# Two modulated layers: attention, convolution, RWKV mixing and product-key expert retrieval

A Trainium2 kernel in raw Bass, and a series of changes to it. Each change is traced through the code, then its result is given.

Each of DEPTH = 2 layers runs as one pass of a loop on all five engines, and the sync engine streams weight blocks of 2048 floats per partition into the four slots of `ring`, held back by `used`. The tensor engine multiplies into PSUM banks, ACT and the vector engine empty them, and Pool does side work such as rope sums, masks and one-hot rows. Late in a layer a routing loop builds one-hot rows in `hot`, multiplies them into gate maps `C`, and stores these to `gates_dram`, whose rows a last loop over 128 key chunks loads back. Counting semaphores order each producer and consumer, `Stages.meet` is a four-engine barrier on `stage`, and much of the memory is a shared region `R` with overlapping views. At a layer's end Pool clears the semaphores listed in `cleared` and releases the other engines through `layer_go`.

## The inputs

The reference program's inputs, by name, type and shape:

~~~text
x: float32 [1, 256, 1024]
c: float32 [1, 1024]
positions: int32 [1, 256]
w_ada: float32 [2, 1024, 6144]
b_ada: float32 [2, 6144]
norm1_g: float32 [2, 1024]
w_in: float32 [2, 1024, 11520]
lam_q1: float32 [2, 64]
lam_k1: float32 [2, 64]
lam_q2: float32 [2, 64]
lam_k2: float32 [2, 64]
att_head_g: float32 [2, 8, 128]
w_att_o: float32 [2, 1024, 1024]
conv_w: float32 [2, 31, 1024]
conv_b: float32 [2, 1024]
conv_ln_g: float32 [2, 1024]
conv_ln_b: float32 [2, 1024]
w_conv_o: float32 [2, 1024, 1024]
rwkv_mu: float32 [2, 3328]
rwkv_w0: float32 [2, 1024]
rwkv_w2: float32 [2, 64, 1024]
rwkv_a0: float32 [2, 1024]
rwkv_a2: float32 [2, 64, 1024]
rwkv_g2: float32 [2, 128, 1024]
rwkv_k_k: float32 [2, 1024]
rwkv_k_a: float32 [2, 1024]
rwkv_r_k: float32 [2, 16, 64]
rwkv_gn_g: float32 [2, 1024]
rwkv_gn_b: float32 [2, 1024]
w_rwkv_o: float32 [2, 1024, 1024]
w_out: float32 [2, 1024, 1024]
norm2_g: float32 [2, 1024]
peer_w_q: float32 [2, 1024, 2048]
peer_key1: float32 [2, 128, 128]
peer_key2: float32 [2, 128, 128]
peer_u: float32 [2, 16384, 1024]
peer_v: float32 [2, 16384, 1024]
final_g: float32 [1024]
~~~

## The kernel

This version passes the check below. Parts that the changes do not touch are left out, as marked.

~~~python
from contextlib import ExitStack
import concourse.bass as bass
from concourse import mybir
import numpy as np
P = 128
T = 256
D = 1024
KD = D // P
TT = T // P
DEPTH = 2
H = 8
RH = 16
HN = 64
TAPS = 31
KEYS = 128
EPS = 1e-6
LN_EPS = 1e-5
GN_EPS = 64e-5
DECAY = float(np.exp(-0.5))
N_ADA, N_Z, N_O = 6 * D // T, 45, 4
ADA = 0
Z = ADA + N_ADA
Z_CONV, Z_RWKV, Z_QK, Z_V, Z_GATE = Z, Z + 8, Z + 21, Z + 29, Z + 33
ATT_O = Z + N_Z
CONV_O = ATT_O + N_O
LORA = CONV_O + N_O
RWKV_O = LORA + 1
W_OUT = RWKV_O + N_O
W_Q = W_OUT + N_O
PEER = W_Q + H * 2 * P // T
CHUNKS = KEYS
BLOCKS = PEER + CHUNKS
SLOTS = 4
BLK = KD * T
PRM = {}
# ... lines 36 to 41 left out
N_PRM = _n
CST = {}
# ... lines 44 to 48 left out
N_CST = _n
LEVELS = 7
GRP = 8
EARLY = 16
VEC_ROWS = ((0,), (0, 1))
def constants():
    c = np.zeros((P, N_CST), np.float32)
    def put(name, a):
        c[:, CST[name][0]:CST[name][1]] = a
# ... lines 58 to 71 left out
def two_pi_parts():
    parts, rest = [], 2.0 * np.pi
    for bits in (7, 11, 30):
        e = 2.0 ** (np.floor(np.log2(rest)) - bits)
        p = np.floor(rest / e) * e
        parts.append(float(p))
        rest -= p
    return parts
class Chain:
    def __init__(self, eng, sem):
        self.eng, self.sem, self.n = eng, sem, 0
    def join(self, ins):
        self.n += 1
        ins.then_inc(self.sem, 1)
        self.eng.wait_ge(self.sem, self.n)
def build(nc, stream, prm_dram, cst_dram, pos_dram, c_dram, fg_dram, x_dram, out_dram, dbg=None):
    F32, F32R, I32, U32 = mybir.dt.float32, mybir.dt.float32r, mybir.dt.int32, mybir.dt.uint32
    ACT, ALU = mybir.ActivationFunctionType, mybir.AluOpType
    X = mybir.AxisListType.X
    with ExitStack() as ctx:
        def sb(name, shape, dt=F32):
            return ctx.enter_context(nc.sbuf_tensor(name, shape, dt))
        def sem(name):
            return ctx.enter_context(nc.semaphore(name))
        region_at = -(-nc.sbuf_base // 32) * 32
        R = sb("region", [P, 32768])
        ring = sb("ring", [P, SLOTS, BLK])
        xT = sb("xT", [P, KD, T])
        hT = sb("hT", [P, KD, T])
        cst = sb("cst", [P, N_CST])
        prm = sb("prm", [P, N_PRM])
        cos2 = sb("cos2", [P, 2, T])
        sin2 = sb("sin2", [P, 2, T])
# ... lines 105 to 111 left out
        ps = ctx.enter_context(nc.psum_tensor("ps", [P, 8, 512], F32))
        def K(name):
            return cst[:, CST[name][0]:CST[name][1]]
        def V(name, i=None):
            a, b = PRM[name]
            return prm[:, a:b] if i is None else prm[:, a + i:a + i + 1]
        def view(off, *shape):
            n = int(np.prod(shape))
            ap = R[:, off:off + n]
            if len(shape) == 1:
                return ap
            names = "abcd"[:len(shape)]
            return ap.rearrange(f"p ({' '.join(names)}) -> p {' '.join(names)}", **{k: s for k, s in zip(names, shape)})
# ... lines 125 to 145 left out
        AR = view(23040, KD, TT, 2, P)
# ... lines 147 to 154 left out
        XY = view(18944, GRP, 2, P)
# ... lines 156 to 170 left out
        seli = view(11520, TT * H, 16)
        ab = view(11776, 2, T)
        abf = view(12288, 2, T)
        i12 = view(12800, TT, 3, P)
        eq = view(16384, 2, T, 16)
        C = [view(16384 * tt, KEYS, P) for tt in range(TT)]
        hot = sb("hot", [P, 2, 8, P])
        act_s = hot[:, 0, :, :].rearrange("p a c -> p (a c)").rearrange("p (n t) -> p n t", n=4)
        act_w = hot[:, 1, :, :].rearrange("p a c -> p (a c)").rearrange("p (n t) -> p n t", n=4)
        def peer(name, off, *shape, dt=F32R):
            return nc.alloc_sbuf_tensor_at(name, [P, *shape], dt, offset=region_at + 4 * off)
        h_hi, h_lo = peer("h_hi", 0, KD, T), peer("h_lo", 2048, KD, T)
        u_hi, u_lo = peer("u_hi", 4096, 2, D), peer("u_lo", 6144, 2, D)
        v_hi, v_lo = peer("v_hi", 8192, 4, D), peer("v_lo", 12288, 4, D)
        w_hi, w_lo = peer("w_hi", 16384, 2, T), peer("w_lo", 16896, 2, T)
        c_row = peer("c_row", 17408, 4, T, dt=F32)
        gates_dram = nc.dram_tensor("gate_rows", (KEYS, P, T), F32, kind="Internal").ap()
        c_row1 = view(4096, D)
        ada_prod = view(5120, 8, D)
        ada_acc = sb("ada_acc", [P, 8])
        stag = sb("stag", [P, 3, 16])
        zero = sb("zero", [P, P])
        landed = [sem(f"block_landed{s}") for s in range(SLOTS)]
        used = sem("block_used")
        bank_read = [sem(f"bank_read{b}") for b in range(4)]
        pe_ch, act_ch, dve_ch, pool_ch = sem("pe_own"), sem("act_own"), sem("dve_own"), sem("pool_own")
        prm_in = sem("prm_landed")
        stage = sem("stage_done")
        names = ("squares", "sumsq", "root", "h_ready", "ada_sum", "zraw_read", "glu_ready", "rope_added",
                 "scores", "scores_read", "masked", "probs", "maps", "maps_T", "maps_T_copied", "att_out", "att_out_copied",
                 "head_ss", "head_root", "proj", "lora_mm", "lora_read", "tok_T", "tok_T_copied", "pairs_mm", "pairs_masked",
                 "z1_mm", "z1_copied", "ct_ready", "dxy_mm", "dxy_added", "rhs_mm", "rhs_copied", "u_mm", "u_copied",
                 "y_mm", "y_copied", "s_mm", "s_copied", "key_mm", "key_read", "route_T", "route_copied",
                 "hot_ready", "gates_mm", "gates_copied", "s_ready", "s_gelu", "w_ready", "acc_ready",
                 "red_mm", "kk_root", "zeroed", "lam_sum", "lam_exp",
                 "att_squares", "conv_act", "lora_act", "gn_squares", "ln_squares", "bonus_prod", "rwkv_out", "merged_ready", "normed",
                 "ln_affine", "decay_sums", "decays", "centred", "top_shifted", "top_exp", "route_ready", "staged",
                 "c_silu", "row_hot", "pool_steps", "half_stored", "first_stored", "rest_stored", "u_hi", "u_lo", "v_hi", "w_raw", "w_hi", "w_split", "mixed", "h_split")
        S = {n: sem(n) for n in names}
        layer_done, layer_go, seen = sem("layer_done"), sem("layer_go"), sem("layer_seen")
        cst_in, first, stored, dbg_s = sem("cst_landed"), sem("first_steps"), sem("stored"), sem("dbg_s")
        c_in = sem("c_landed")
        row_in = [sem(f"gate_row_landed{i}") for i in range(4)]
        cleared = [c_in, *row_in, *landed, used, *bank_read, pe_ch, act_ch, dve_ch, pool_ch, prm_in, stage, *S.values()]
        block = ctx.enter_context(nc.Block())
        def gi(n):
            return n - Z if n < LORA else n - Z - 1
        def bank(n):
            return gi(n) % 4
        def bank_wait(eng, n):
            if gi(n) // 4:
                eng.wait_ge(bank_read[bank(n)], gi(n) // 4)
        def was_read(eng, n):
            eng.wait_ge(bank_read[bank(n)], gi(n) // 4 + 1)
        def pair(n):
            return ps[:, bank(n), :].rearrange("p (a t) -> p a t", a=2)
        def gate_blocks(u, place):
            if place == 0:
                return [Z_GATE + (u if u < 4 else 4 + 2 * (u - 4))]
            return [Z_GATE + 5 + 2 * (u - 4)] if u >= 4 else []
        class Stages:
            def __init__(self, eng):
                self.eng, self.k = eng, 0
            def meet(self):
                self.k += 1
                self.eng.drain().then_inc(stage, 1)
                self.eng.wait_ge(stage, 4 * self.k)
        def layer_end(eng, l, clears=False):
            if not clears:
                eng.drain().then_inc(layer_done, 1)
                eng.wait_ge(layer_go, l + 1)
                eng.sem_inc(seen, 1)
            else:
                eng.drain()
                eng.wait_ge(layer_done, l * 4 + 4)
                eng.sem_inc(seen, 1)
                for s in cleared:
                    eng.sem_clear(s)
                eng.sem_inc(layer_go, 1)
        @block.sync
        def _(sp):
# ... lines 252 to 255 left out
            with sp.Fori(0, DEPTH) as l:
                sp.dma_start(prm[:, :], prm_dram[l]).then_inc(prm_in, 16)
                sp.dma_start(c_row1, c_dram).then_inc(c_in, 16)
                for n in range(SLOTS):
                    sp.dma_start(ring[:, n, :], stream[l * BLOCKS + n]).then_inc(landed[n], 16)
                with sp.Fori(1, BLOCKS // SLOTS) as g:
                    for j in range(SLOTS):
                        sp.wait_ge(used, g * SLOTS + (j - SLOTS + 1))
                        sp.dma_start(ring[:, j, :], stream[l * BLOCKS + g * SLOTS + j]).then_inc(landed[j], 16)
                for n in range(BLOCKS // SLOTS * SLOTS, BLOCKS):
                    sp.wait_ge(used, n - SLOTS + 1)
                    sp.dma_start(ring[:, n % SLOTS, :], stream[l * BLOCKS + n]).then_inc(landed[n % SLOTS], 16)
                layer_end(sp, l)
            sp.wait_ge(S["normed"], 1)
            sp.dma_start(out_dram, hT[:, :, :]).then_inc(stored, 16)
            sp.wait_ge(stored, 16)
        @block.tensor
        def _(pe):
            mm = nc.tensor.matmul
            def arrived(n):
                pe.wait_ge(landed[n % SLOTS], 16 * (n // SLOTS + 1))
            def project(n, src, token_major=False):
                arrived(n)
                bank_wait(pe, n)
                w, o = blk[n % SLOTS], pair(n)
                for a in range(2):
                    for k in range(KD):
                        if token_major:
                            ins = mm(o[:, a, :], src[:, k, a * P:(a + 1) * P], w[:, k, :], start=k == 0, stop=k == KD - 1)
                        else:
                            ins = mm(o[:, a, :], w[:, k, a * P:(a + 1) * P], src[:, k, :], start=k == 0, stop=k == KD - 1)
                ins.then_inc(used, 1)
            def norm_sum(count):
                pe.wait_ge(S["squares"], count)
                for k in range(KD):
                    ins = mm(ps[:, 4, 0:T], ones, sqx[:, k, :], start=k == 0, stop=k == KD - 1)
                ins.then_inc(S["sumsq"], 1)
            def head_sums(src, w):
                for k in range(KD):
                    ins = mm(ps[:, 4 + k // 2, (k % 2) * T:(k % 2 + 1) * T], w, src[:, k, :], start=True, stop=True)
                ins.then_inc(S["red_mm"], 1)
            def total_sum(src):
                for k in range(KD):
                    ins = mm(ps[:, 4, 0:T], ones, src[:, k, :], start=k == 0, stop=k == KD - 1)
                ins.then_inc(S["red_mm"], 1)
            pe.wait_ge(cst_in, 64)
            with pe.Fori(0, DEPTH) as l:
                st = Stages(pe)
                norm_sum(1)
                pe.wait_ge(S["h_ready"], 1)
                for n in range(Z, Z_GATE):
                    project(n, hT, token_major=n >= Z_V)
                st.meet()
                for u in range(8):
                    tt, b = u // 4, u % 4
                    nk = P * (tt + 1)
                    if u:
                        pe.wait_ge(S["att_out_copied"], u)
# ... lines 314 to 352 left out
                for m in range(4):
                    if m:
                        pe.wait_ge(S["lora_read"], m)
                    for a in range(2):
# ... lines 357 to 360 left out
                        ins = mm(ps[:, 6, o], lw[:, 1, cols], rw[:, 25, :], start=True, stop=True)
                    ins.then_inc(S["lora_mm"] if m < 3 else used, 1)
                st.meet()
                head_sums(yT, head_ones)
# ... lines 365 to 459 left out
                def key_scores(h):
                    was_read(pe, W_Q + h)
                    if h >= 4:
                        pe.wait_ge(S["key_read"], h - 3)
                    for tt in range(TT):
                        for c in range(2):
                            kT = prm[:, PRM["keys"][0] + c * KEYS:PRM["keys"][0] + (c + 1) * KEYS]
                            ins = mm(ps[:, 4 + h % 4, (2 * tt + c) * P:(2 * tt + c + 1) * P], q2[:, 2 * h + c, tt * P:(tt + 1) * P], kT,
                                     start=True, stop=True)
                    ins.then_inc(S["key_mm"], 1)
# ... lines 470 to 477 left out
                        ins = nc.tensor.transpose(ps[:, tt, j * P:(j + 1) * P], i12[:, tt, j, :], ident)
                ins.then_inc(S["route_T"], 1)
                st.meet()
                with pe.Fori(0, T // 16) as g:
                    for q in range(4):
                        pe.wait_ge(S["hot_ready"], g * 4 + (q + 1))
                        pe.wait_ge(S["row_hot"], g * 4 + (q + 2))
                        pe.wait_ge(S["gates_copied"], g * 4 + (q + 1))
                        for t in range(4):
                            s = (4 * q + t) % 8
                            ins = mm(ps[:, q, t * P:(t + 1) * P], hot[:, 1, s, :], hot[:, 0, s, :], start=True, stop=True)
                        ins.then_inc(S["gates_mm"], 1)
                st.meet()
                for b in range(4):
                    mm(ps[:, 4 + b, :], zero[:, :], K("pair_mask"), start=True, stop=False, skip_group_check=True)
                pe.wait_ge(S["h_split"], 1)
                def scores(c, g=0):
                    pe.wait_ge(S["u_lo"], 4 * g + (c + 1))
                    if c >= 4:
                        pe.wait_ge(S["s_gelu"], 4 * g + (c - 3))
                    for k in range(KD):
                        uh, ul = (u[:, c % 2, k * P:(k + 1) * P] for u in (u_hi, u_lo))
                        for i, (x, y) in enumerate(((uh, h_hi), (uh, h_lo), (ul, h_hi))):
                            ins = mm(ps[:, c % 4, 0:T], x, y[:, k, :], start=k == 0 and i == 0, stop=k == KD - 1 and i == 2)
                    ins.then_inc(S["s_ready"], 1)
                def mix(c, g=0):
                    pe.wait_ge(used, 4 * g + (PEER + c + 1))
                    pe.wait_ge(S["w_split"], 4 * g + (c + 1))
                    for k in range(KD):
                        vh, vl = (v[:, c % 4, k * P:(k + 1) * P] for v in (v_hi, v_lo))
                        for x, y in ((vh, w_hi), (vh, w_lo), (vl, w_hi)):
                            ins = mm(ps[:, 4 + k // 2, (k % 2) * T:(k % 2 + 1) * T], x, y[:, c % 2, :],
                                     start=False, stop=False, skip_group_check=True)
                    ins.then_inc(S["mixed"], 1)
                scores(0)
                scores(1)
# ... lines 514 to 529 left out
        def _(act):
            A = nc.scalar.activation
            def norm_root(count):
                A(sqx, xT[:, :, :], ACT.Square).then_inc(S["squares"], 1)
                act.wait_ge(S["sumsq"], count)
                A(rstd[:, :], ps[:, 4, 0:T], ACT.Sqrt, bias=eps[0], scale=1.0 / D).then_inc(S["root"], 1)
# ... lines 536 to 539 left out
            with act.Fori(0, DEPTH) as l:
                st, ch = Stages(act), Chain(act, act_ch)
                act.wait_ge(c_in, 16)
                A(c_row1, c_row1, ACT.Silu).then_inc(S["c_silu"], 1)
                norm_root(1)
                act.wait_ge(S["lam_sum"], 1)
                A(small[:, 102:104], small[:, 100:102], ACT.Exp).then_inc(S["lam_exp"], 1)
                act.wait_ge(S["h_ready"], 1)
                act.wait_ge(S["zeroed"], 1)
                for i in range(8):
                    n = Z_CONV + i
                    act.wait_ge(used, n + 1)
                    if i >= 2:
                        was_read(act, n - 2)
                    A(glu[:, i % 2, :], pair(n)[:, 1, :], ACT.Sigmoid).then_inc(S["glu_ready"], 1)
                for i in range(13):
                    n = Z_RWKV + i
                    act.wait_ge(used, n + 1)
                    if i >= 2:
                        act.wait_ge(S["zraw_read"], i - 1)
                    A(zraw[:, i % 2, :, 1:T + 1], pair(n), ACT.Copy).then_inc(bank_read[bank(n)], 1)
                for i in range(4):
                    n = Z_V + i
                    act.wait_ge(used, n + 1)
                    A(vtok[:, :, i * T:(i + 1) * T], pair(n), ACT.Copy).then_inc(bank_read[bank(n)], 1)
                st.meet()
                def gate(n):
                    i = n - Z_GATE
                    act.wait_ge(used, n + 1)
                    A(gates[:, 2 * i:2 * i + 2, :], pair(n), ACT.Sigmoid).then_inc(bank_read[bank(n)], 1)
                for u in range(8):
                    tt, b = u // 4, u % 4
# ... lines 572 to 582 left out
                    A(atT[:, :, 0:tt + 1, :], ps[:, 6:8, T:].rearrange("p j (k q) -> p j k q", k=2)[:, :, 0:tt + 1, :],
                      ACT.Copy).then_inc(S["maps_T_copied"], 1)
                    for n in gate_blocks(u, 1):
                        gate(n)
                    act.wait_ge(S["att_out"], u + 1)
                    A(ao[:, 2 * b:2 * b + 2, tt * P:(tt + 1) * P],
                      ps[:, 4, T:].rearrange("p (j q) -> p j q", j=2), ACT.Copy).then_inc(S["att_out_copied"], 1)
                st.meet()
                A(sqw, ao, ACT.Square).then_inc(S["att_squares"], 1)
# ... lines 592 to 600 left out
                A(rw[0:64, 24, :], rw[0:64, 24, :], ACT.Tanh)
                A(rw[:, 25, :], rw[:, 25, :], ACT.Sigmoid).then_inc(S["lora_act"], 1)
                for m in range(4):
                    if m < 3:
                        act.wait_ge(S["lora_mm"], m + 1)
                    else:
                        act.wait_ge(used, LORA + 1)
                    for a in range(2):
                        k = 2 * m + a
# ... lines 610 to 623 left out
                for u in range(8):
# ... lines 625 to 627 left out
                    else:
                        dst = (bt if u < 6 else kt)[:, (u % 2) * 512:(u % 2 + 1) * 512]
                    A(dst, ps[:, 4, :], ACT.Copy).then_inc(S["tok_T_copied"], 1)
                for g in range(4):
                    for lev in range(1, LEVELS):
# ... lines 633 to 636 left out
                    for tt in range(TT):
                        e = g * TT + tt
                        act.wait_ge(S["rhs_mm"], e + 1)
                        A(rhs_u[:, 0:4, :], ps[:, 6, 0:T].rearrange("p (s i) -> p s i", s=4), ACT.Copy).then_inc(S["rhs_copied"], 1)
                        act.wait_ge(S["u_mm"], e + 1)
                        A(uu[:, 0:4, :], ps[:, 7, 0:T].rearrange("p (s i) -> p s i", s=4), ACT.Copy).then_inc(S["u_copied"], 1)
                        act.wait_ge(S["y_mm"], e + 1)
                        A(yT[:, 2 * g:2 * g + 2, tt * P:(tt + 1) * P], ps[:, 6, 0:T].rearrange("p (s q) -> p s q", s=2),
                          ACT.Copy).then_inc(S["y_copied"], 1)
                st.meet()
                act.wait_ge(S["centred"], 1)
# ... lines 648 to 653 left out
                for h in range(H + 1):
                    if h < H:
                        n = W_Q + h
                        act.wait_ge(used, n + 1)
                        A(q2[:, 2 * h:2 * h + 2, :], pair(n), ACT.Copy).then_inc(bank_read[bank(n)], 1)
                    if h:
                        act.wait_ge(S["key_mm"], h)
                        A(scs[:, h - 1, :, :], ps[:, 4 + (h - 1) % 4, :].rearrange("p (a t) -> p a t", a=4), ACT.Copy).then_inc(S["key_read"], 1)
                act.wait_ge(S["top_shifted"], 1)
                A(top, top, ACT.Exp).then_inc(S["top_exp"], 1)
# ... lines 664 to 668 left out
                for tt in range(TT):
                    with act.Fori(0, P // 16) as g:
                        for q in range(4):
                            act.wait_ge(S["gates_mm"], g * 4 + (P // 4 * tt + q + 1))
                            A(C[tt][:, :, bass.ds(g * 16 + 4 * q, 4)], ps[:, q, :].rearrange("p (t i) -> p i t", t=4), ACT.Copy)\
                                .then_inc(S["gates_copied"], 1)
                    act.wait_ge(S["gates_copied"], 4 + P // 4 * (tt + 1))
                    to = gates_dram[:, :, tt * P:(tt + 1) * P].rearrange("i p t -> p i t")
                    if tt == 0:
                        act.dma_start(to, C[0]).then_inc(S["half_stored"], 16)
                    else:
                        act.dma_start(to[:, :EARLY], C[1][:, :EARLY]).then_inc(S["first_stored"], 16)
                        act.dma_start(to[:, EARLY:], C[1][:, EARLY:]).then_inc(S["rest_stored"], 16)
                act.wait_ge(S["half_stored"], 16)
                act.wait_ge(S["first_stored"], 16)
                st.meet()
                for c in range(2):
                    act.dma_start(c_row[:, c, :], gates_dram[c]).then_inc(row_in[c], 16)
                def split_hi(c, which, g=0):
                    slot = (PEER + c) % SLOTS
                    if which == "u":
                        act.wait_ge(landed[slot], 16 * g + 16 * ((PEER + c) // SLOTS + 1))
                        if c >= 2:
                            act.wait_ge(S["s_ready"], 4 * g + (c - 1))
                        A(u_hi[:, c % 2, :], ring[:, slot, 0:D], ACT.Copy).then_inc(S["u_hi"], 1)
                    else:
                        if c >= 4:
                            act.wait_ge(S["mixed"], 4 * g + (c - 3))
                        A(v_hi[:, c % 4, :], ring[:, slot, D:], ACT.Copy).then_inc(S["v_hi"], 1)
                def gelu(c, g=0, more=True):
                    if c >= 2:
                        act.wait_ge(S["w_split"], 4 * g + (c - 1))
                    if more:
                        i = (c + 2) % 4
                        act.dma_start(c_row[:, i, :], gates_dram[4 * g + (c + 2)]).then_inc(row_in[i], 16)
                    act.wait_ge(S["s_ready"], 4 * g + (c + 1))
                    A(act_s[:, c % 4, :], ps[:, c % 4, 0:T], ACT.Gelu).then_inc(S["s_gelu"], 1)
                def act_step(i, g=0):
                    if i + 1 >= 0:
                        gelu(i + 1, g, more=i + 3 < CHUNKS)
                    if i + 3 < CHUNKS:
                        split_hi(i + 3, "u", g)
                    if 0 <= i + 2 < CHUNKS:
                        split_hi(i + 2, "v", g)
                for i in range(-3, 2):
                    act_step(i)
                act.wait_ge(S["rest_stored"], 16)
                with act.Fori(0, CHUNKS // 4 - 2) as g:
                    for i in range(2, 6):
                        act_step(i, g)
                for i in range(CHUNKS - 6, CHUNKS - 1):
                    act_step(i)
                st.meet()
# ... lines 722 to 724 left out
        def _(dve):
            vec = nc.vector
            def modulate(which, shift, count, gains=None):
                dve.wait_ge(S["root"], count)
                ch.join(vec.reciprocal(rstd[:, :], rstd[:, :]))
                for k in range(KD):
                    g1 = gs[:, which, k:k + 1] if gains is None else gains[:, k:k + 1]
                    ins = vec.scalar_tensor_tensor(hT[:, k, :], xT[:, k, :], g1, rstd[:, :], ALU.mult, ALU.mult)
                if shift is None:
                    ins.then_inc(S["normed"], 1)
                    return
                ch.join(ins)
                for k in range(KD):
                    ins = vec.tensor_scalar(hT[:, k, :], hT[:, k, :], ada[:, shift + k:shift + k + 1], None, ALU.add)
                ins.then_inc(S["h_ready"], 1)
# ... lines 740 to 757 left out
            vec.tensor_copy(cos2[:, 1, :], cos2[:, 0, :])
            vec.tensor_scalar(sin2[:, 1, :], sin2[:, 0, :], -1.0, None, ALU.mult).then_inc(first, 1)
            dve.wait_ge(first, 3)
            with dve.Fori(0, DEPTH) as l:
# ... lines 762 to 766 left out
                vec.tensor_reduce(small[:, 100:102], prod, X, ALU.add).then_inc(S["lam_sum"], 1)
                dve.wait_ge(S["c_silu"], 1)
                with dve.Fori(0, N_ADA // SLOTS) as g:
                    for j in range(SLOTS):
                        dve.wait_ge(landed[j], 16 * g + 16)
                        for a in range(2):
                            ins = vec.tensor_tensor_reduce(ada_prod[:, 2 * j + a], ring[:, j, a * D:(a + 1) * D], c_row1, 1.0, 0.0, ALU.mult, ALU.add,
                                                           ada_acc[:, 2 * j + a:2 * j + a + 1])
                        ins.then_inc(used, 1)
                    dve.wait_ge(used, g * SLOTS + SLOTS)
                    vec.tensor_tensor(ada[:, bass.ds(g * 8, 8)], ada_acc[:, :], prm[:, bass.ds(g * 8, 8)], ALU.add)\
                        .then_inc(S["ada_sum"], 1)
                    dve.wait_ge(S["ada_sum"], g + 1)
                for w in range(2):
                    vec.scalar_tensor_tensor(gs[:, w, :], ada[:, 24 * w + 8:24 * w + 16], 1.0, V("norm1_g" if w == 0 else "norm2_g"),
                                             ALU.add, ALU.mult)
                    ins = vec.tensor_scalar(gate1[:, w, :], ada[:, 24 * w + 16:24 * w + 24], 1.0, None, ALU.add)
                ch.join(ins)
                modulate(0, 0, 1)
                dve.wait_ge(S["h_ready"], 1)
                dve.wait_ge(S["zeroed"], 1)
                for i in range(8):
                    n = Z_CONV + i
                    dve.wait_ge(S["glu_ready"], i + 1)
                    vec.tensor_tensor(upad[:, i, TAPS - 1:], pair(n)[:, 0, :], glu[:, i % 2, :], ALU.mult)\
                        .then_inc(bank_read[bank(n)], 1)
                def taps(a, b):
                    for tap in range(a, b):
                        for k in range(KD):
                            if tap == 0:
                                ins = vec.tensor_scalar(cy[:, k, :], upad[:, k, 0:T], V("conv_w", k), V("conv_b", k), ALU.mult, ALU.add)
                            else:
                                ins = vec.scalar_tensor_tensor(cy[:, k, :], upad[:, k, tap:tap + T], V("conv_w", tap * KD + k),
                                                               cy[:, k, :], ALU.mult, ALU.add)
                        ch.join(ins)
                was_read(dve, Z_CONV + 6)
                was_read(dve, Z_CONV + 7)
                for i in range(13):
# ... lines 805 to 809 left out
                    for a in range(2):
                        ins = vec.scalar_tensor_tensor(out[:, a, :], out[:, a, :], V("mu", 2 * i + a), z[:, a, 1:T + 1], ALU.mult, ALU.add)
                    ins.then_inc(S["zraw_read"], 1)
                    taps(TAPS * i // 21, TAPS * (i + 1) // 21)
                for i in range(8):
                    n = Z_QK + i
                    dve.wait_ge(used, n + 1)
                    if i >= 2:
                        dve.wait_ge(S["rope_added"], i - 1)
                    vec.tensor_tensor(ropet[:, i % 2, 0, :, :], pair(n), cos2[:, :, :], ALU.mult)
                    vec.tensor_tensor(ropet[:, i % 2, 1, :, :], pair(n), sin2[:, :, :], ALU.mult).then_inc(bank_read[bank(n)], 1)
                    taps(TAPS * (13 + i) // 21, TAPS * (14 + i) // 21)
                st.meet()
# ... lines 823 to 862 left out
                for i in range(4):
                    n = ATT_O + i
                    dve.wait_ge(used, n + 1)
                    vec.tensor_tensor(merged[:, 2 * i:2 * i + 2, :], pair(n), gates[:, 2 * i:2 * i + 2, :], ALU.mult)\
                        .then_inc(bank_read[bank(n)], 1)
# ... lines 868 to 984 left out
                for i in range(4):
                    n = W_OUT + i
                    dve.wait_ge(used, n + 1)
                    for a in range(2):
                        k = 2 * i + a
                        ins = vec.scalar_tensor_tensor(xT[:, k, :], pair(n)[:, a, :], gate1[:, 0, k:k + 1], xT[:, k, :], ALU.mult, ALU.add)
                    ins.then_inc(bank_read[bank(n)], 1)
                st.meet()
                modulate(1, 24, 4)
# ... lines 994 to 1030 left out
                def by_group(a):
                    return a.rearrange("p (m o) -> p m o", o=1).broadcast_to([P, TT * H, 16])
                ch.join(vec.tensor_copy(small[:, 40:56], top[:, :, 0]))
                vec.tensor_tensor(top, top, by_group(small[:, 40:56]), ALU.subtract).then_inc(S["top_shifted"], 1)
                abu, sf = ab.bitcast(U32), selu.rearrange("p m k -> p (m k)")
                vec.tensor_copy(tif, tiu)
# ... lines 1037 to 1052 left out
                dve.wait_ge(S["top_exp"], 1)
                ch.join(vec.tensor_reduce(small[:, 56:72], top, X, ALU.add))
                ch.join(vec.reciprocal(small[:, 56:72], small[:, 56:72]))
                vec.tensor_tensor(i12[:, :, 2, :].rearrange("p t (h k) -> p t h k", h=H), top.rearrange("p (t h) k -> p t h k", t=TT),
                                  by_group(small[:, 56:72]).rearrange("p (t h) k -> p t h k", t=TT), ALU.mult).then_inc(S["route_ready"], 1)
                st.meet()
                with dve.Fori(0, T // 16) as g:
                    dve.wait_ge(S["row_hot"], g * 4 + 1)
                    vec.tensor_copy(stag[:, :, :], route[:, :, bass.ds(g * 16, 16)]).then_inc(S["staged"], 1)
                    dve.wait_ge(S["staged"], g + 1)
                    for q in range(4):
                        dve.wait_ge(S["gates_copied"], g * 4 + (q + 3))
                        for t in range(4):
                            u = 4 * q + t
                            if t in VEC_ROWS[q % 2]:
                                vec.tensor_scalar(hot[:, 1, u % 8, :], K("iota"), stag[:, 1, u:u + 1], None, ALU.is_equal)
                            ins = vec.tensor_scalar(hot[:, 0, u % 8, :], K("iota"), stag[:, 0, u:u + 1], stag[:, 2, u:u + 1],
                                                    ALU.is_equal, ALU.mult)
                        ins.then_inc(S["hot_ready"], 1)
                    dve.wait_ge(S["hot_ready"], g * 4 + 4)
                dve.wait_ge(S["half_stored"], 16)
                ch.join(vec.tensor_copy(h_hi[:, :, :], hT[:, :, :]))
                vec.tensor_tensor(h_lo[:, :, :], hT[:, :, :], h_hi[:, :, :].bitcast(F32), ALU.subtract).then_inc(S["h_split"], 1)
                st.meet()
                def split_lo(c, which, g=0):
                    slot = (PEER + c) % SLOTS
                    if which == "u":
                        dve.wait_ge(S["u_hi"], 4 * g + (c + 1))
                        vec.tensor_tensor(u_lo[:, c % 2, :], ring[:, slot, 0:D], u_hi[:, c % 2, :].bitcast(F32), ALU.subtract)\
                            .then_inc(S["u_lo"], 1)
                    else:
                        dve.wait_ge(S["v_hi"], 4 * g + (c + 1))
                        vec.tensor_tensor(v_lo[:, c % 4, :], ring[:, slot, D:], v_hi[:, c % 4, :].bitcast(F32), ALU.subtract)\
                            .then_inc(used, 1)
                def weigh(c, g=0):
                    dve.wait_ge(row_in[c % 4], 16 * g + 16 * (c // 4 + 1))
                    dve.wait_ge(S["s_gelu"], 4 * g + (c + 1))
                    w = act_w[:, c % 2, :]
                    vec.tensor_tensor(w, act_s[:, c % 4, :], c_row[:, c % 4, :], ALU.mult).then_inc(S["w_raw"], 1)
                    if c >= 2:
                        dve.wait_ge(S["mixed"], 4 * g + (c - 1))
                    dve.wait_ge(S["w_raw"], 4 * g + (c + 1))
                    vec.tensor_copy(w_hi[:, c % 2, :], w).then_inc(S["w_hi"], 1)
                    dve.wait_ge(S["w_hi"], 4 * g + (c + 1))
                    vec.tensor_tensor(w_lo[:, c % 2, :], w, w_hi[:, c % 2, :].bitcast(F32), ALU.subtract).then_inc(S["w_split"], 1)
                def dve_step(i, g=0):
                    if i + 1 >= 0:
                        weigh(i + 1, g)
                    if i + 3 < CHUNKS:
                        split_lo(i + 3, "u", g)
                    if 0 <= i + 2 < CHUNKS:
                        split_lo(i + 2, "v", g)
# ... lines 1105 to 1121 left out
        def _(pool):
            gp = nc.gpsimd
            with pool.Fori(0, DEPTH) as l:
                st = Stages(pool)
                pool.wait_ge(S["h_ready"], 1)
                gp.memset(zraw[:, :, :, 0:1], 0.0)
                gp.memset(upad[:, :, 0:TAPS - 1], 0.0).then_inc(S["zeroed"], 1)
                for i in range(8):
                    was_read(pool, Z_QK + i)
                    t = ropet[:, i % 2, :, :, :]
                    gp.tensor_tensor(qk[:, i, 0, :], t[:, 0, 0, :], t[:, 1, 1, :], ALU.add)
                    gp.tensor_tensor(qk[:, i, 1, :], t[:, 0, 1, :], t[:, 1, 0, :], ALU.add).then_inc(S["rope_added"], 1)
                for _ in range(6):
                    st.meet()
                for g in range(4):
                    pool.wait_ge(S["pairs_masked"], (g + 1) * GRP)
                    for lev in range(LEVELS):
                        lm = K("merge_mask")[:, lev * P:(lev + 1) * P].rearrange("p (o q) -> p o q", o=1).broadcast_to([P, 4, P])
                        for half in range(2):
                            e = (g * LEVELS + lev) * 2 + half
                            if e >= 2:
                                pool.wait_ge(S["z1_mm"], e - 1)
                            if lev == 1:
                                pool.wait_ge(S["dxy_added"], e - 1)
                            hs = slice(half * 4, half * 4 + 4)
                            gp.tensor_tensor(Ct[:, hs, :], Gm[:, hs, 0, :], lm, ALU.mult).then_inc(S["ct_ready"], 1)
                for _ in range(3):
                    st.meet()
                pool.sem_inc(S["row_hot"], 1)
                with pool.Fori(0, T // 16) as g:
                    for q in range(4):
                        if q == 0:
                            pool.wait_ge(S["staged"], g + 1)
                        pool.wait_ge(S["gates_copied"], g * 4 + (q + 3))
                        pool.sem_inc(S["pool_steps"], 1)
                        for t in range(4):
                            u = 4 * q + t
                            if t not in VEC_ROWS[q % 2]:
                                ins = gp.tensor_scalar(hot[:, 1, u % 8, :], K("iota"), stag[:, 1, u:u + 1], None, ALU.is_equal)
                        ins.then_inc(S["row_hot"], 1)
                for _ in range(2):
                    st.meet()
                layer_end(pool, l, clears=True)
def lay_out(inputs):
    f = lambda n: np.asarray(inputs[n])
    L = DEPTH
    stream = np.empty((L * BLOCKS, P, BLK), np.float32)
    def tiles(w):
        n = w.shape[1] // T
        return w.reshape(KD, P, n, T).transpose(2, 1, 0, 3).reshape(n, P, BLK)
# ... lines 1172 to 1197 left out
        def put(name, a):
            prm[l, :, PRM[name][0]:PRM[name][1]] = a
# ... lines 1200 to 1219 left out
def kernel(**inputs):
    import concourse.bacc as _bacc
    from concourse.bass_utils import run_bass_kernel_spmd as _run
    nc = _bacc.Bacc("TRN2", target_bir_lowering=False, num_devices=1)
    arrays = lay_out(inputs)
    args = [nc.dram_tensor(f"in_{n}", a.shape, mybir.dt.from_np(a.dtype), kind="ExternalInput").ap() for n, a in arrays.items()]
    out = nc.dram_tensor("out", (P, KD, T), mybir.dt.float32, kind="ExternalOutput").ap()
    build(nc, *args, out)
    r = _run(nc, [{f"in_{n}": a for n, a in arrays.items()}], core_ids=[0])
    return np.ascontiguousarray(r.results[0]["out"].transpose(2, 1, 0).reshape(1, T, D))
~~~

## The check

Each version is built for the chip and then run in the instruction-level simulator with its race detector on. The run must end, and the outputs must be finite and agree with the reference within bounds. A version can fail by a data race (a PSUM bank conflict among them), a semaphore race, a deadlock, NaN or inf, wrong values, a read of memory that it has not written, or a refusal by the build. The simulator fills memory that was never written with NaN and refuses most reads of bytes that still belong to an earlier tile.

## Change 1, to the kernel above

~~~diff
--- before.py
+++ after.py
@@ -188,7 +188,7 @@
         c_row1 = view(4096, D)
         ada_prod = view(5120, 8, D)
         ada_acc = sb("ada_acc", [P, 8])
-        stag = sb("stag", [P, 3, 16])
+        stag = sb("stag", [P, 2, 3, 16])
         zero = sb("zero", [P, P])
         landed = [sem(f"block_landed{s}") for s in range(SLOTS)]
         used = sem("block_used")
@@ -481,7 +481,7 @@
                 with pe.Fori(0, T // 16) as g:
                     for q in range(4):
                         pe.wait_ge(S["hot_ready"], g * 4 + (q + 1))
-                        pe.wait_ge(S["row_hot"], g * 4 + (q + 2))
+                        pe.wait_ge(S["row_hot"], g * 4 + (q + 6))
                         pe.wait_ge(S["gates_copied"], g * 4 + (q + 1))
                         for t in range(4):
                             s = (4 * q + t) % 8
@@ -1056,20 +1056,21 @@
                 vec.tensor_tensor(i12[:, :, 2, :].rearrange("p t (h k) -> p t h k", h=H), top.rearrange("p (t h) k -> p t h k", t=TT),
                                   by_group(small[:, 56:72]).rearrange("p (t h) k -> p t h k", t=TT), ALU.mult).then_inc(S["route_ready"], 1)
                 st.meet()
-                with dve.Fori(0, T // 16) as g:
-                    dve.wait_ge(S["row_hot"], g * 4 + 1)
-                    vec.tensor_copy(stag[:, :, :], route[:, :, bass.ds(g * 16, 16)]).then_inc(S["staged"], 1)
-                    dve.wait_ge(S["staged"], g + 1)
-                    for q in range(4):
-                        dve.wait_ge(S["gates_copied"], g * 4 + (q + 3))
+                with dve.Fori(0, T // 32) as g:
+                    for q in range(8):
+                        r = q // 4
+                        if q % 4 == 0:
+                            dve.wait_ge(S["row_hot"], g * 8 + (4 * r + 1))
+                            vec.tensor_copy(stag[:, r], route[:, :, bass.ds(g * 32 + 16 * r, 16)]).then_inc(S["staged"], 1)
+                            dve.wait_ge(S["staged"], g * 2 + (r + 1))
+                        dve.wait_ge(S["gates_copied"], g * 8 + (q + 3))
                         for t in range(4):
-                            u = 4 * q + t
+                            u, at_ring = 4 * (q % 4) + t, (4 * q + t) % 8
                             if t in VEC_ROWS[q % 2]:
-                                vec.tensor_scalar(hot[:, 1, u % 8, :], K("iota"), stag[:, 1, u:u + 1], None, ALU.is_equal)
-                            ins = vec.tensor_scalar(hot[:, 0, u % 8, :], K("iota"), stag[:, 0, u:u + 1], stag[:, 2, u:u + 1],
+                                vec.tensor_scalar(hot[:, 1, at_ring, :], K("iota"), stag[:, r, 1, u:u + 1], None, ALU.is_equal)
+                            ins = vec.tensor_scalar(hot[:, 0, at_ring, :], K("iota"), stag[:, r, 0, u:u + 1], stag[:, r, 2, u:u + 1],
                                                     ALU.is_equal, ALU.mult)
                         ins.then_inc(S["hot_ready"], 1)
-                    dve.wait_ge(S["hot_ready"], g * 4 + 4)
                 dve.wait_ge(S["half_stored"], 16)
                 ch.join(vec.tensor_copy(h_hi[:, :, :], hT[:, :, :]))
                 vec.tensor_tensor(h_lo[:, :, :], hT[:, :, :], h_hi[:, :, :].bitcast(F32), ALU.subtract).then_inc(S["h_split"], 1)
@@ -1147,17 +1148,18 @@
                             gp.tensor_tensor(Ct[:, hs, :], Gm[:, hs, 0, :], lm, ALU.mult).then_inc(S["ct_ready"], 1)
                 for _ in range(3):
                     st.meet()
-                pool.sem_inc(S["row_hot"], 1)
-                with pool.Fori(0, T // 16) as g:
-                    for q in range(4):
-                        if q == 0:
-                            pool.wait_ge(S["staged"], g + 1)
-                        pool.wait_ge(S["gates_copied"], g * 4 + (q + 3))
+                pool.sem_inc(S["row_hot"], 5)
+                with pool.Fori(0, T // 32) as g:
+                    for q in range(8):
+                        r = q // 4
+                        if q % 4 == 0:
+                            pool.wait_ge(S["staged"], g * 2 + (r + 1))
+                        pool.wait_ge(S["gates_copied"], g * 8 + (q + 3))
                         pool.sem_inc(S["pool_steps"], 1)
                         for t in range(4):
-                            u = 4 * q + t
+                            u = 4 * (q % 4) + t
                             if t not in VEC_ROWS[q % 2]:
-                                ins = gp.tensor_scalar(hot[:, 1, u % 8, :], K("iota"), stag[:, 1, u:u + 1], None, ALU.is_equal)
+                                ins = gp.tensor_scalar(hot[:, 1, (4 * q + t) % 8, :], K("iota"), stag[:, r, 1, u:u + 1], None, ALU.is_equal)
                         ins.then_inc(S["row_hot"], 1)
                 for _ in range(2):
                     st.meet()
~~~

The change gives stag two halves, unrolls the routing loops of the vector and Pool engines to 32 tokens, starts row_hot at 5, shifts the tensor engine's row_hot wait to match, and drops the vector engine's closing hot_ready wait. Two things are to be checked: whether each refill of stag[:, r] follows every read of its old contents, and whether each matmul's row_hot count implies its hot rows are written.

Number the four-token groups J = 8g + q and the refills m = 2g + r. Pool adds 5 to `row_hot`, then 1 per group. Refill m awaits `g * 8 + (4 * r + 1)`, which is 4m + 1 = 5 + 4(m - 1): Pool is through with refill m - 2, the last user of that half. Refills 0 and 1 await 1 and 5, met at once.

The vector engine's own reads are covered by `gates_copied`. ACT's `4 + P // 4 * (tt + 1)` after 32 copies shows a starting credit of 4, so group 4m - 1, awaiting 4m + 2, has the copies of groups up to 4m - 3. Each copy follows its matmuls, and those followed `hot_ready`. Refill m - 2 ended at group 4m - 5.

The tensor engine's group G awaits `g * 4 + (q + 6)`, or 5 + (G + 1), so Pool's groups 0 to G are written; the last count, 69, is 5 plus Pool's 8 x 8 increments. Vector rows come under `hot_ready` at G + 1. All three engines index slots by `(4 * q + t) % 8`, so each matmul reads finished rows.

Verdict: it passes the check.

Result: the version passed the check.

## Change 2, to the kernel above

~~~diff
--- before.py
+++ after.py
@@ -1145,7 +1145,7 @@
                                 pool.wait_ge(S["dxy_added"], e - 1)
                             hs = slice(half * 4, half * 4 + 4)
                             gp.tensor_tensor(Ct[:, hs, :], Gm[:, hs, 0, :], lm, ALU.mult).then_inc(S["ct_ready"], 1)
-                for _ in range(3):
+                for _ in range(4):
                     st.meet()
                 pool.sem_inc(S["row_hot"], 1)
                 with pool.Fori(0, T // 16) as g:
~~~

The change makes Pool call st.meet() four times instead of three between its Ct loop and its first increment of row_hot. Two things are to be checked: whether Pool's calls of meet in a layer equal in number those of each other engine sharing stage, and whether Pool can reach sem_inc on row_hot while the vector and tensor engines wait for that semaphore.

`meet` adds 1 to `stage` and waits for `4 * self.k`, with `k` counted by each engine for itself. No engine can add its (k + 1)th before all four have added their kth, so the four must call `meet` equally often in a layer. In the version it starts from, which completes, Pool calls it 6 + 3 + 2 = 11 times. ACT's last two calls stand after its routing loop, so nine precede it. Pool's calls now number 6 + 4 + 2 = 12, one more than each other engine's.

The excess is met at Pool's tenth call, which now stands before `pool.sem_inc(S["row_hot"], 1)`. Nine full meetings give 36, Pool's own increment makes 37, and it waits for 40: the other three must each reach their tenth.

Their tenth calls stand behind their routing loops. The vector engine opens its loop with `dve.wait_ge(S["row_hot"], g * 4 + 1)`, and the count is 0 until Pool moves. The tensor engine awaits `hot_ready` at 1 from the vector engine. ACT awaits `gates_mm` at 1 from the tensor engine. Pool waits for all three, so the circle is closed.

Verdict: it deadlocks.

Result: the version deadlocked.

~~~text
DeadlockException: Deadlock detected!
simulate(): machine quiescent with 5 timeline(s) still parked — deadlock:
  Core 0: PE waits for DVE, DVE waits for PL, PL waits for ACT, ACT waits for PE.
  The program has branches, so an instruction said to be still to come may never run.
  Core 0: PE is stuck at I-2844 (RegisterAlu, just before kernel.py:488): hot_ready (Sem158) is 0 and must be >= 1. DVE I-5599 (TensorScalarPtr, kernel.py:1069) would add 1, but comes 8 instructions after I-6223, where DVE is stuck; 3 more instructions would add to it.
  Core 0: DVE is stuck at I-6223 (FusedRegOps, just before kernel.py:1061): row_hot (Sem188) is 0 and must be >= 1. PL I-6014 (EventSemaphore) would add 1, but PL is stuck at it; 4 more instructions would add to it.
[cut]
~~~

## Change 3, to the kernel above

~~~diff
--- before.py
+++ after.py
@@ -205,7 +205,7 @@
                  "red_mm", "kk_root", "zeroed", "lam_sum", "lam_exp",
                  "att_squares", "conv_act", "lora_act", "gn_squares", "ln_squares", "bonus_prod", "rwkv_out", "merged_ready", "normed",
                  "ln_affine", "decay_sums", "decays", "centred", "top_shifted", "top_exp", "route_ready", "staged",
-                 "c_silu", "row_hot", "pool_steps", "half_stored", "first_stored", "rest_stored", "u_hi", "u_lo", "v_hi", "w_raw", "w_hi", "w_split", "mixed", "h_split")
+                 "c_silu", "row_hot", "pool_steps", "gates_stored", "first_stored", "u_hi", "u_lo", "v_hi", "w_raw", "w_hi", "w_split", "mixed", "h_split")
         S = {n: sem(n) for n in names}
         layer_done, layer_go, seen = sem("layer_done"), sem("layer_go"), sem("layer_seen")
         cst_in, first, stored, dbg_s = sem("cst_landed"), sem("first_steps"), sem("stored"), sem("dbg_s")
@@ -675,11 +675,11 @@
                     act.wait_ge(S["gates_copied"], 4 + P // 4 * (tt + 1))
                     to = gates_dram[:, :, tt * P:(tt + 1) * P].rearrange("i p t -> p i t")
                     if tt == 0:
-                        act.dma_start(to, C[0]).then_inc(S["half_stored"], 16)
+                        act.dma_start(to, C[0]).then_inc(S["gates_stored"], 16)
                     else:
                         act.dma_start(to[:, :EARLY], C[1][:, :EARLY]).then_inc(S["first_stored"], 16)
-                        act.dma_start(to[:, EARLY:], C[1][:, EARLY:]).then_inc(S["rest_stored"], 16)
-                act.wait_ge(S["half_stored"], 16)
+                        act.dma_start(to[:, EARLY:], C[1][:, EARLY:]).then_inc(S["gates_stored"], 16)
+                act.wait_ge(S["gates_stored"], 16)
                 act.wait_ge(S["first_stored"], 16)
                 st.meet()
                 for c in range(2):
@@ -712,7 +712,7 @@
                         split_hi(i + 2, "v", g)
                 for i in range(-3, 2):
                     act_step(i)
-                act.wait_ge(S["rest_stored"], 16)
+                act.wait_ge(S["gates_stored"], 32)
                 with act.Fori(0, CHUNKS // 4 - 2) as g:
                     for i in range(2, 6):
                         act_step(i, g)
@@ -1070,7 +1070,7 @@
                                                     ALU.is_equal, ALU.mult)
                         ins.then_inc(S["hot_ready"], 1)
                     dve.wait_ge(S["hot_ready"], g * 4 + 4)
-                dve.wait_ge(S["half_stored"], 16)
+                dve.wait_ge(S["gates_stored"], 16)
                 ch.join(vec.tensor_copy(h_hi[:, :, :], hT[:, :, :]))
                 vec.tensor_tensor(h_lo[:, :, :], hT[:, :, :], h_hi[:, :, :].bitcast(F32), ALU.subtract).then_inc(S["h_split"], 1)
                 st.meet()
~~~

The change replaces half_stored and rest_stored with one semaphore, gates_stored, awaited at 16 for the C[0] store and at 32 for both stores. Two things are to be checked: whether gates_stored at 32 covers every gates_dram row loaded after that wait, and whether gates_stored can reach 16 only once the whole C[0] store has landed, given that the C[1][:, EARLY:] store increments it too.

`gates_stored` receives 16 from the `C[0]` store and 16 from the `C[1][:, EARLY:]` store, so 32 needs both complete. After that wait the steps begin with `gelu(3)`, which loads row 5; rows below EARLY = 16 have their second half under `first_stored`, awaited earlier. Before it only rows 0 to 4 are loaded. The wait at 32 covers what follows it.

ACT issues the `C[0]` store after tt = 0, copies 32 more groups, and issues both `C[1]` stores without awaiting the first. Nothing it awaits in between depends on the vector engine having passed `dve.wait_ge(S["gates_stored"], 16)`. The second 16 is therefore unordered against that wait, and either store can feed it.

A chip is exposed too. By the Trainium skill's DMA page each DMA engine adds its own 1, so eight engines done with both stores make 16 while eight still read `C[0]`. The vector engine would then write `h_hi` and `h_lo`, floats 0 to 4095 of the region, over `C[0]`'s 0 to 16383. ACT's own wait at 16, after both issues, is as weak.

Verdict: it fails with a semaphore race.

Result: the version failed with a semaphore race.

~~~text
SemaphoreRace: Activation (I-3924) increments semaphore 190:gates_stored from 16 to 32 and is not ordered after DVE (I-5630)'s wait for it >= 16, which can be met by Activation (I-3870) (incremented it to 16) and also by this update: on hardware the wait may pass after either.
~~~
